# A change to a kernel

A Trainium2 kernel in raw Bass. Each change is traced through the code before it is run; then its result is given, and at the end why.

## The inputs

From the reference program:

~~~python
D_MODEL = 1024
BATCH = 1
SEQ = 512
DEPTH = 2
N_MIXERS = 3
HEAD_DIM = 64
DIFF_HEADS = D_MODEL // (2 * HEAD_DIM)
ATTN_QBLOCK = 128
DIL_HEADS = D_MODEL // HEAD_DIM
DIL_PATTERNS = ((128, 1), (512, 4), (2048, 16))
DIL_QBLOCK = 64
RWKV_HEADS = D_MODEL // HEAD_DIM
DECAY_LORA = 64
AAA_LORA = 64
GATE_LORA = 128
MEM_LEN = 256
XATT_HEADS = 4
D_FF = 2816
CONV_WIDTH = 3
ALPHA = (2 * DEPTH) ** 0.25
BETA = (8 * DEPTH) ** -0.25
LN_EPS = 1e-5
GN_EPS = 64e-5
NEG_INF = -1e30
N_A = len(range(0, DEPTH, N_MIXERS))
N_B = len(range(1, DEPTH, N_MIXERS))
N_C = len(range(2, DEPTH, N_MIXERS))
DEPTH_2 = 1
CHUNK = 64
GLA_HEADS = 4
GLA_DK = 64
GLA_DV = 128
GLA_GATE_RANK = 16
GLA_TAU = 16.0
ATT_HEADS = 8
ATT_DH = 64
IDX_HEADS = 8
IDX_DH = 32
TOPK_MAX = 256
Q_BLOCK = CHUNK
REL_BUCKETS = 32
REL_MAX_DIST = 128
N_GROUPS = 4
EXPERTS_PER_GROUP = 8
N_EXPERTS = N_GROUPS * EXPERTS_PER_GROUP
EXPERT_TOPK = 2
D_EXPERT = 128
EPS = 1e-6
GLA_QK_W = GLA_HEADS * GLA_DK
def setup_inputs(seed=0):
    out = dict(first_inputs(seed))
    for name, value in second_inputs(seed + 1).items():
        if name != "x":
            out[name + "_2"] = value
    return out
def setup_inputs(seed=0):
    import zlib
    import numpy as np
    out = dict(_drawn_inputs(seed))
    spreads = {}
    factors = {'diff_lambda': 5.7,
     'diff_subln': 3.174,
     'ffn_conv_b': 3.189,
     'g_gla_2': 10.674,
     'g_q_2': 8.0,
     'g_k_2': 8.0,
     'b_rg_2': 26.809,
     'b_re_2': 17.576,
     'rel_bias_2': 4.168,
     'g_ffn_2': 2.86}
    for name, (base, spread) in spreads.items():
        noise = np.random.default_rng([zlib.crc32(name.encode()), seed]).standard_normal(out[name].shape)
        drawn = base * np.exp(spread * noise) if base else spread * noise
        out[name] = jnp.asarray(drawn.astype(out[name].dtype))
    for name, factor in factors.items():
        out[name] = (out[name] * factor).astype(out[name].dtype)
    return out
~~~

## The kernel

This version passes the check below. Parts that the changes do not touch are left out, as marked.

~~~python
import math
from contextlib import ExitStack
import numpy as np
import concourse.bass as bass
from concourse import mybir
F32 = mybir.dt.float32
F32R = mybir.dt.float32r
I32 = mybir.dt.int32
ALU = mybir.AluOpType
ACT = mybir.ActivationFunctionType
AX_X = mybir.AxisListType.X
P = 128
T = 512
TT = T // P
D = 1024
KC = D // P
# ... lines 17 to 28 left out
EXPERTS, GROUPS, PER_GROUP = 32, 4, 8
SLOTS = 64
STATIC, SPILL = EXPERTS // 2, 8
# ... lines 32 to 37 stand in the diff
DIFF_SLOPES = [2.0 ** -(h + 1) for h in range(DIFF_H)]
SLOPES = [2.0 ** (-8.0 * (h + 1) / DIL_H) for h in range(DIL_H)]
SPLITS = [256, 256, 512, 512, 16, 512, 512, 512, 256, 32, 8, 1024, 1024]
(C_QA, C_KA, C_VA, C_RA, C_AL, C_QB, C_KB, C_VB, C_QI, C_KI, C_WI, C_GA, C_GB, _) = [
    int(v) for v in np.cumsum([0] + SPLITS)]
R_LNG, R_LNB, R_GMIX, R_GFFN, R_SUBLN, R_GGLA, R_GQ, R_GK = 0, 48, 96, 104, 112, 113, 114, 115
# ... lines 44 to 57 left out
    def at(self):
        return slice(self.base, self.base + 1) if self.reg is None or self.step == 0 else bass.ds(self.v, 1)
def tables():
    f = np.float32
    eye = np.eye(P, dtype=f)
    half = np.zeros((P, P), f)
# ... lines 64 to 67 left out
    idx = np.tile(np.arange(PER_GROUP, dtype=f), 16)
    const = np.concatenate([eye, half, np.full((P, P), 1 / D, f), np.full((P, P), 1 / P, f), later, rep,
                            np.broadcast_to(idx, (P, P))], axis=1)
    p, m = t[:, None], np.arange(ZW)[None, :]
    dist = np.abs(m - ZC - p).astype(f)
    diff_bias = -8 * dist
    u = p - t[None, :]
    near = np.abs(4 * np.tile(u, (1, 7)) + np.repeat(3 - np.arange(7), P)[None, :])
    far = np.abs(u)
    dil_bias = np.concatenate([np.where(near <= 64, -8 * near, MASKED), np.where(far <= 64, -32 * far, MASKED),
                               np.where(far % 4 == 0, -32 * far, MASKED)], axis=1).astype(f)
    inv_slope = np.repeat(1 / np.array(SLOPES).reshape(DIL_H // 2, 2).T, 64, axis=0).astype(f)
    rel = np.arange(-511, 512)
    n = np.abs(rel)
    large = 8 + sum((n >= b).astype(int) for b in (12, 16, 23, 32, 46, 64, 91))
    bucket = np.where(rel > 0, 16, 0) + np.where(n < 8, n, large)
    onehot = (np.arange(32)[:, None] == bucket[None, :]).astype(f) * 8
    onehot = np.concatenate([onehot, np.zeros((32, 1), f)], axis=1)
    e = np.arange(EXPERTS)
    first = e % STATIC * P + e // STATIC * SLOTS
    alike = np.concatenate([first, STATIC * P - SLOTS - first, SLOTS * np.arange(1, 8), np.arange(2 * SPILL),
                            P * np.arange(PAIRS + 1)])
# ... lines 90 to 96 stand in the diff
def program(nc, a, out):
    with ExitStack() as ctx:
        base = (nc.sbuf_base + 31) // 32 * 32
        def at(name, kb, shape, dt=F32):
            return nc.alloc_sbuf_tensor_at(name, shape, dt, offset=base + int(kb * 1024))
        def sem(name):
            return ctx.enter_context(nc.semaphore(name))
        X = at("X", 0, [P, KC, T])
# ... lines 105 to 109 left out
        const = at("const", 96, [P, 7, P])
        ident, half_mean, mean_d, mean_p, later, rep32, idx8 = (const[:, n, :] for n in range(7))
# ... lines 112 to 190 left out
        p_from = at("p_from", 201.75, [P, 2 * TT, PAIRS + 1])
        p_few = at("p_few", 202.5625, [P, 104])
        p_gather = at("p_gather", 203, [P, PAIRS], I32)
        p_scatter = at("p_scatter", 203.09375, [P, PAIRS], I32)
        p_share = at("p_share", 203.1875, [P, PAIRS])
        p_weights = at("p_weights", 203.28125, [P, 2 * SPILL], I32)
        p_junk = at("p_junk", 203.34375, [P, 2, PAIRS])
        p_listed = at("p_listed", 102, [P, 2 * TT, 3, PAIRS])
        p_pair = at("p_pair", 104.5, [P, 2 * TT, PAIRS])
        p_slot = at("p_slot", 203.75, [P, 2 * TT, P])
        x_tok = [at(f"x_tok{n}", kb, [P, D]) for n, kb in enumerate((88, 92, 102, 106))]
        e_rows = at("e_rows", 162, [P, 4, D])
        e_xt = [at(f"e_xt{n}", kb, [P, KC, P]) for n, kb in enumerate((203.75, 110))]
        e_sg = at("e_sg", 12, [P, 2, P])
# ... lines 205 to 213 stand in the diff
        s_z02 = at("s_z02", A0 + 54, [P, 2, T])
        gate_a = at("gate_a", A0 + 38, [P, KC, T])
# ... lines 216 to 223 left out
        ps = ctx.enter_context(nc.psum_tensor("ps", [P, 8, T], F32))
        flat = ps[:, :, :].rearrange("p b n -> p (b n)")
        token_rows = nc.dram_tensor("token_rows", [T, D], F32).ap()
        shares = nc.dram_tensor("shares", [2 * T, D], F32).ap()
        next_values = nc.dram_tensor("next_values", [P, 2, D], F32).ap()
        zscratch = nc.dram_tensor("z_scratch", [8, 1024], F32).ap()
        zcopies = nc.dram_tensor("z_copies", [8, P, 1024], F32).ap()
# ... lines 231 to 254 left out
        raw_in = [sem("raw_in0"), sem("raw_in1")]
        hi_done, lo_done = sem("hi_done"), sem("lo_done")
        chunk_done = sem("chunk_done")
        drained = [sem("drained0"), sem("drained1")]
        rows_landed = [sem(f"rows_landed{n}") for n in range(4)]
        tables_in, p_in, m_in, lam_in, zs_out = (sem(n) for n in ("tables_in", "p_in", "m_in", "lam_in", "zs_out"))
        zc_out, mean_mm, keep_mm = sem("zc_out"), sem("mean_mm"), sem("keep_mm")
        z_line = sem("z_line")
        lam_step = sem("lam_step")
        xh_ready, xl_ready = sem("xh_ready"), sem("xl_ready")
        scaled, sq_done, acc_s_done, acc_q_done = sem("scaled"), sem("sq_done"), sem("acc_s_done"), sem("acc_q_done")
        stat_mm, ln_act, ln_dve = sem("stat_mm"), sem("ln_act"), sem("ln_dve")
        cent, nrm, z_ready = sem("cent"), sem("nrm"), sem("z_ready")
        d_qk, d_scored, d_negm, d_exp, d_rec, d_mix = (sem("d_" + n) for n in ("qk", "scored", "negm", "exp", "rec", "mix"))
        d_half, d_tr, d_ptr, d_pv, d_osb, d_st, d_ln, d_on, d_z = (
            sem("d_" + n) for n in ("half", "tr", "ptr", "pv", "osb", "st", "ln", "on", "z"))
        ah_ready, al_ready = sem("ah_ready"), sem("al_ready")
        lbias_in = sem("lbias_in")
        l_qk, l_scored, l_negm, l_exp, l_rec, l_mix, l_tr, l_ptr, l_pv, l_ah, l_al = (
            sem("l_" + n) for n in ("qk", "scored", "negm", "exp", "rec", "mix", "tr", "ptr", "pv", "ah", "al"))
        mh_done, ml_done = sem("mh_done"), sem("ml_done")
        nv_out, nv_in = m_in, lam_in
        x_qk, x_max, x_negm, x_exp, x_rec, x_mix, x_tr, x_ptr, x_pv, x_ah, x_al = (
            sem("x_" + n) for n in ("qk", "max", "negm", "exp", "rec", "mix", "tr", "ptr", "pv", "ah", "al"))
        sm_done, wi_tr, wi_s, i_qk, i_relu, i_acc, i_cut, i_mask, i_edge = (
            sem(n) for n in ("sm_done", "wi_tr", "wi_s", "i_qk", "i_relu", "i_acc", "i_cut",
                             "i_mask", "i_edge"))
        wa_in, g_mm, g_abs, g_la, g_ex, g_kd, g_state, g_o, g_sq, g_st_mm, g_ln, g_n, g_y, \
            g_hh, g_ll = (sem(n) for n in ("wa_in", "g_mm", "g_abs", "g_la", "g_ex", "g_kd",
                                           "g_state", "g_o", "g_sq", "g_st_mm", "g_ln", "g_n", "g_y", "g_hh",
                                           "g_ll"))
        q_sq, q_mm, q_ln, q_n = (sem("q_" + n) for n in ("sq", "mm", "ln", "n"))
        lines_in = [sem("lines_in0"), sem("lines_in1")]
        gated = sem("gated")
        s_bm, s_qk, s_scored, s_negm, s_exp, s_rec, s_mix, s_tr, s_ptr, s_pv, s_hh, s_ll = (
# ... lines 290 to 303 stand in the diff
        NORM_AT = [(n + 1, 3 * n + 3) for n in range(6)] + [(6, 20), (8, 22)]
# ... lines 305 to 331 left out
            return s_z13[hd][:] if p % 2 else s_z02[:, hd]
# ... lines 333 to 367 stand in the diff
            return ps[:, 6 + p % 2, 0:P]
        def landed(eng, p):
            eng.wait_ge(e_out[p % 4], 16 * (p // 4) + 16)
# ... lines 371 to 378 left out
        def emptied(eng, u):
            eng.wait_ge(drained[slot_of(u)], (u.half() * 2 + 2).v)
        def over(eng, u0, n, body, peel=2):
# ... lines 382 to 385 left out
            if pairs > 1:
                with eng.Fori(0, pairs) as i:
# ... lines 388 to 396 left out
        def _(sp):
# ... lines 398 to 415 left out
            for n in range(4):
                sp.dma_start(X[:, 2 * n:2 * n + 2, :], a["x"][:, 2 * n:2 * n + 2, :]).then_inc(rows_landed[n], 16)
            square(Lin(1), qkv, D)
            sp.dma_start(lamb[:, :, :].rearrange("p a b -> p (a b)"),
                         a["diff_lambda"].rearrange("o a b -> o (a b)").to_broadcast([P, 256])).then_inc(lam_in, 16)
            sp.dma_start(par[:], a["params"]).then_inc(p_in, 16)
            sp.dma_start(const[:], a["const"].rearrange("p (n m) -> p n m", m=P)).then_inc(tables_in, 16)
            sp.dma_start(hot[:], a["onehot"]).then_inc(tables_in, 16)
            sp.dma_start(relb[:], a["rel_bias_2"]).then_inc(tables_in, 16)
            def diff_unit(u):
                square(Lin(u), qkv, u // 3 * UC + u % 3 * D)
            sp.dma_start(d_bias[:], a["diff_bias"]).then_inc(tables_in, 16)
# ... lines 428 to 437 left out
            def after_attention(layer, w_o):
# ... lines 439 to 444 left out
                sp.dma_start(memory_in[:], a["mem"]).then_inc(m_in, 16)
# ... lines 446 to 472 left out
            for n, unit in enumerate(dil_first()):
                dil_load(*unit)
                if n == 1:
                    sp.wait_ge(x_ptr, TT)
                    sp.dma_start(l_bias[:], a["dil_bias"]).then_inc(lbias_in, 16)
                    sp.dma_start(inv_slope, a["inv_slope"]).then_inc(lbias_in, 16)
            next_values_out(1)
            sp.wait_ge(zs_out, 16)
            for h in range(8):
                sp.dma_start(zcopies[h:h + 1, :, :], zscratch[h:h + 1, :].unsqueeze(1).to_broadcast([1, P, 1024])
                             ).then_inc(zc_out, 16)
# ... lines 484 to 494 left out
            sp.dma_start(walpha[64:80, :], a["w_alpha2_2"][0]).then_inc(wa_in, 16)
            sp.dma_start(walpha[80:81, :], a["b_alpha_2"]).then_inc(wa_in, 16)
            sp.dma_start(sm_t[80:81, :], a["one_row"]).then_inc(wa_in, 16)
# ... lines 498 to 501 left out
                square(Lin(U_RA + k), w_in, C_RA + k * UC)
# ... lines 503 to 511 stand in the diff
                for k in range(2):
# ... lines 513 to 521 left out
            sp.wait_ge(zc_out, 16 * 8)
# ... lines 523 to 533 left out
            br_s = a["w_br_att_2"][0].rearrange("(k p) n -> p k n", p=P)
            over(sp, U_BR, KC, lambda u, k: load(
# ... lines 536 to 544 stand in the diff
            statics = [p for p in range(PAIRS) if ORDER[p] < STATIC]
            sp.wait_ge(chunk_done, 2 * U_OUT)
            sp.wait_ge(b_sum, KC)
            expert_weights(statics[0])
            sp.dma_start(m_rb[:, 0:EXPERTS], a["b_re_2"].to_broadcast([P, EXPERTS])).then_inc(route_in, 16)
            sp.dma_start(m_rb[:, EXPERTS:36], a["b_rg_2"].to_broadcast([P, GROUPS])).then_inc(route_in, 16)
# ... lines 551 to 553 left out
            expert_weights(statics[1])
            sp.wait_ge(z_ready, KC * 8)
            sp.dma_start(route[:], a["route"]).then_inc(route_in, 16)
            for t in range(TT):
                sp.wait_ge(r_act, t + 2)
                sp.dma_start(token_rows[t * P:(t + 1) * P, :], e_tok[:, t, :]).then_inc(x_sent, 16)
# ... lines 560 to 578 stand in the diff
        def _(pool):
            def low(u, n=UC):
# ... lines 581 to 612 left out
            pool.wait_ge(p_mm, TT)
            pool.memset(e_rows[:], 0.0).then_inc(cleared, 1)
            pool.wait_ge(cleared, 2)
            pool.wait_ge(x_sent, LINES_BEFORE + 16 * TT)
            pool.wait_ge(placed, 2 * TT + 2)
            def gather(p):
                if p >= 4:
                    pool.wait_ge(e_xtr, p - 3)
                pool.indirect_dma_start(e_rows[:, p % 4, :], None, token_rows,
# ... lines 622 to 634 stand in the diff
                pool.indirect_dma_start(shares,
                                        bass.IndirectOffsetOnAxis(ap=p_scatter[:, ORDER[p]:ORDER[p] + 1], axis=0),
                                        e_y[:, p % 4, :], None, bounds_check=2 * T - 1, oob_is_err=False
                                        ).then_inc(e_out[p % 4], 16)
            def add_to_result(p):
                pool.wait_ge(e_ya, p + 1)
                pool.wait_ge(e_yd, p + 1)
# ... lines 642 to 664 stand in the diff
            pool.wait_ge(y_kept, LINES_BEFORE + 16 * TT)
            for p in range(KEPT, PAIRS):
                add_to_result(p)
            for p in range(PAIRS - 4, PAIRS):
                landed(pool, p)
        @block.scalar
        def _(act):
# ... lines 672 to 680 left out
            def bank(j):
# ... lines 682 to 684 left out
            def copy_half(u, j, dst, func=ACT.Copy, scale=1.0):
                done(u, j)
                act.activation(dst(j), bank(j), func, scale=scale).then_inc(drained[slot_of(u)], 1)
# ... lines 688 to 694 left out
            for c in range(KC):
                act.wait_ge(rows_landed[c // 2], 16)
                act.activation(xh[:, c], X[:, c], ACT.Copy).then_inc(xh_ready, 1)
# ... lines 698 to 702 left out
            act.wait_ge(p_in, 16)
            act.activation(subln8, par[:, 0, R_SUBLN:R_SUBLN + 1], ACT.Copy, scale=1 - LAMBDA_INIT)
            def bias_line():
# ... lines 706 to 709 left out
                act.dma_start(zscratch, zline[:]).then_inc(zs_out, 16)
# ... lines 711 to 773 left out
            for n in range(DIFF_ITEMS + 6):
                if n == TT:
                    act.wait_ge(zs_out, 16)
# ... lines 777 to 877 left out
            def square_one(u, k, n, j):
# ... lines 879 to 881 left out
                act.activation(t2[:, j:j + 1], X[:, c.at(), :], ACT.Square).then_inc(sq_done, 1)
# ... lines 883 to 898 left out
            def memory(layer):
                for b in range(4):
                    act.wait_ge(m_in, 48 * layer + 16)
                    act.activation(mh[:, 2 * b:2 * b + 2, :], memory_in[:, 2 * b:2 * b + 2, :], ACT.Copy
                                   ).then_inc(mh_done, 1)
            def after_attention(layer):
# ... lines 905 to 966 left out
                for part, width in enumerate(HIDDEN_PARTS):
                    def hidden(u, k):
# ... lines 969 to 972 left out
                        act.activation(f_c[:, b], bank(0), ACT.Identity, scale=w1, bias=bias).then_inc(f_cd, 1)
# ... lines 974 to 990 left out
            act.wait_ge(lbias_in, 32)
# ... lines 992 to 1013 left out
            act.activation(wi_row, ps[:, 4, 0:32].rearrange("p (t n) -> p t n", t=TT), ACT.Copy, scale=1 / 16
                           ).then_inc(wi_s, 1)
# ... lines 1016 to 1133 left out
            def gate_raw(u, k, j):
# ... lines 1135 to 1140 left out
                act.activation(dst, bank(j), ACT.Copy).then_inc(drained[slot_of(u)], 1)
            def gate(u, k, halves=range(2)):
                for j in halves:
# ... lines 1144 to 1146 left out
                    act.activation(gate_b[:, 2 * k + j], bank(j), ACT.Sigmoid).then_inc(drained[slot_of(u)], 1)
# ... lines 1148 to 1187 left out
            for t in range(TT):
                act.wait_ge(p_mm, t + 1)
                b = (4, 6, 2, 4)[t]
# ... lines 1191 to 1196 stand in the diff
            x_rows(1)
            act.wait_ge(r_step, 21)
# ... lines 1199 to 1204 left out
            def turned_rows(p):
                act.wait_ge(e_xtr, p + 1)
                if p == 1:
                    act.wait_ge(placed, 2 * TT + 4)
# ... lines 1209 to 1216 left out
            def hidden_copy(p):
                act.wait_ge(e_htr, p + 1)
                if p >= 2:
                    act.wait_ge(e_down, p - 1)
                act.activation(e_ht[:, p % 2], hidden_turn(p), ACT.Copy).then_inc(e_hcopy, 1)
            def result_rows(p):
                act.wait_ge(e_down, p + 1)
                if p >= 4:
                    landed(act, p - 4)
                act.activation(e_y[:, p % 4, 0:T], ps[:, 4], ACT.Copy).then_inc(e_ya, 1)
# ... lines 1227 to 1237 left out
        def _(dve):
            def bank(j):
# ... lines 1240 to 1242 left out
            def own(sem_, value):
                dve.wait_ge(sem_, value.v if isinstance(value, Lin) else value)
# ... lines 1245 to 1247 left out
            for c in range(KC):
                dve.wait_ge(xh_ready, c + 1)
                dve.tensor_tensor(xl[:, c], X[:, c], xh[:, c].bitcast(F32), ALU.subtract).then_inc(xl_ready, 1)
            dve.wait_ge(lam_in, 16)
# ... lines 1252 to 1254 left out
            for n in range(2):
                dve.reduce_sum(lam_s[:, n:n + 1], lamb[:, 2 * n, :], axis=AX_X).then_inc(lam_step, 1)
# ... lines 1257 to 1265 left out
            def diff_score(n):
                h, i, b = n // TT, n % TT, n % 2
                if n == 0:
                    dve.wait_ge(tables_in, 64)
# ... lines 1270 to 1393 left out
            def next_values_copy(half):
                def after(k):
# ... lines 1396 to 1398 left out
                    for j in range(2):
                        done(u, j)
                        dve.tensor_copy(next_v[:, j, k, :], bank(j)[:, 0:UC]).then_inc(drained[slot_of(u)], 1)
                return after
            def norm(n, rms=False, keep=False, values=None):
                event, on_act = NORM_AT[n]
                def centre(c):
                    dve.tensor_tensor(X[:, c], X[:, c], ps[:, MEAN], ALU.subtract).then_inc(cent, 1)
# ... lines 1407 to 1416 left out
                for c in range(KC + 1):
                    if c < KC:
# ... lines 1419 to 1424 left out
                        dve.tensor_tensor(t2[:, c % 2], X[:, c], ps[:, RSTD], ALU.mult).then_inc(nrm, 1)
# ... lines 1426 to 1432 left out
            def after_attention(layer):
# ... lines 1434 to 1492 left out
                for part, width in enumerate(HIDDEN_PARTS):
                    def hidden(u, k):
# ... lines 1495 to 1507 left out
                        dve.tensor_tensor(f_y[:, b], f_g[:, b], bank(1), ALU.mult).then_inc(drained[s], 1)
# ... lines 1509 to 1533 left out
            dve.wait_ge(wi_s, 1)
# ... lines 1535 to 1551 left out
            for i in range(1, TT):
                w = P * (i + 1)
                row = i_m(i, 0, w)
                own(i_edge, i + 2)
                for r in range(ROUNDS):
                    n = (i - 1) * ROUNDS + r
                    own(i_cut, 2 * n)
                    dve.max(m8, row).then_inc(i_cut, 1)
                    own(i_cut, 2 * n + 1)
                    dve.match_replace(row, m8, row, TAKEN).then_inc(i_cut, 1)
                own(i_cut, 2 * i * ROUNDS)
                dve.tensor_scalar(row, row, -2e38, MASKED, ALU.is_gt, ALU.mult).then_inc(i_mask, 1)
# ... lines 1564 to 1599 left out
            for n in range(8):
                if n % 4 == 0:
                    dve.wait_ge(q_ln, 3 + n // 4)
                x, row = ((s_q, R_GQ), (s_k, R_GK))[n // 4]
# ... lines 1604 to 1651 left out
            dve.wait_ge(route_in, CLEARED)
            dve.memset(p_run[:], 0.0).then_inc(placed, 1)
# ... lines 1654 to 1688 left out
            row, pairs_up, slot = p_few[:, 64:72], p_few[:, 72:80], p_few[:, 80:88]
# ... lines 1690 to 1730 left out
            dve.wait_ge(p_mm, TT + 1)
# ... lines 1732 to 1763 left out
            dve.tensor_reduce(row, p_rows[:].rearrange("p c t e -> p (c t) e"), AX_X, ALU.add).then_inc(p_step, 1)
            own(p_step, 13)
            dve.tensor_tensor(p_from[:], row.unsqueeze(2).to_broadcast([P, 2 * TT, PAIRS + 1]),
                              pair_row.unsqueeze(1).to_broadcast([P, 2 * TT, PAIRS + 1]), ALU.is_ge).then_inc(p_step, 1)
            own(p_step, 14)
            dve.tensor_reduce(pairs_up, p_from[:], AX_X, ALU.add).then_inc(p_step, 1)
            dve.tensor_tensor(p_pair[:], p_from[:, :, 0:PAIRS], p_from[:, :, 1:PAIRS + 1], ALU.subtract).then_inc(p_step, 1)
# ... lines 1771 to 1778 left out
            for n in range(2 * TT):
                dve.tensor_scalar(p_slot[:, n], places, slot[:, n:n + 1], None, ALU.is_equal).then_inc(placed, 1)
# ... lines 1781 to 1786 left out
            dve.wait_ge(p_mm, TT + 2)
            own(p_step, 20)
            listed_rows(0, p_gather[:], no_token).then_inc(placed, 1)
            listed_rows(1, p_scatter[:], no_share).then_inc(placed, 1)
# ... lines 1791 to 1799 left out
            dve.tensor_scalar(p_weights[:], spill_of, float(P), own_row, ALU.mult, ALU.add).then_inc(placed, 1)
# ... lines 1801 to 1805 left out
            def hidden_product(p):
# ... lines 1807 to 1809 left out
                dve.scalar_tensor_tensor(out=e_hid[:, p % 2], in0=hidden_bank(p)[:, P:2 * P],
                                         scalar=p_share[:, ORDER[p]:ORDER[p] + 1], in1=e_sg[:, p % 2],
                                         op0=ALU.mult, op1=ALU.mult).then_inc(e_prod, 1)
            def result_rows(p):
                dve.wait_ge(e_down, p + 1)
                if p >= 4:
                    landed(dve, p - 4)
                dve.tensor_copy(e_y[:, p % 4, T:D], ps[:, 5]).then_inc(e_yd, 1)
# ... lines 1818 to 1823 stand in the diff
                if p < PAIRS:
                    hidden_product(p)
                if p + 1 < PAIRS:
                    turned_rows(p + 1)
# ... lines 1828 to 1838 stand in the diff
                pe.wait_ge(lo_done, (u + 1).v)
                return slot_of(u)
            def free(u, j):
                if u.base >= 1:
                    before = u + -1
                    pe.wait_ge(drained[slot_of(before)], (before.half() * 2 + (j + 1)).v)
            def flip(dst, src):
                return pe.transpose(dst, src, ident)
# ... lines 1847 to 1958 left out
            def differential(ready):
# ... lines 1960 to 1962 left out
                pe.wait_ge(tables_in, 64)
# ... lines 1964 to 2013 left out
            def dil_step(n, units):
                dil_scores(n)
                for q in range(TT):
                    if units:
                        u, _, _, group = units[0]
# ... lines 2019 to 2021 left out
                for u, _, _, group in units[1:]:
# ... lines 2023 to 2026 left out
            def dilated(ready):
                for unit, (u, _, _, group) in enumerate(dil_first()):
# ... lines 2029 to 2034 left out
                for n, (pg, j) in enumerate(DIL_STEPS):
                    dil_step(n, dil_units(pg, j))
                for n in range(len(DIL_STEPS) - 2, len(DIL_STEPS)):
# ... lines 2038 to 2043 stand in the diff
                pe.matmul(ps[:, MEAN], mean_d, acc_s[:, 0], start=True, stop=False)
                pe.wait_ge(acc_q_done, KC * n + KC)
                pe.matmul(ps[:, SQUARE], mean_d, acc_q[:], start=True, stop=False)
                pe.wait_ge(drained[last % 2], last // 2 * 2 + 2)
                pe.matmul(ps[:, MEAN], mean_d, X[:, KC - 1], start=False, stop=True).then_inc(mean_mm, 1)
# ... lines 2049 to 2053 left out
            def after_attention(layer):
# ... lines 2055 to 2114 left out
                over(pe, U_MO[layer], 4, lambda u, k: columns(
                    u, ah, al, ready=(lambda kc: pe.wait_ge(x_al, KC * layer + kc + 1)) if k.base == 0 else None))
# ... lines 2117 to 2122 stand in the diff
                    over(pe, u0, width, lambda u, k: columns(u, xh, xl, ready=first if k.base == 0 else None))
                    over(pe, u0 + width, 4, lambda u, k: columns(
                        u, ah, al, kcs=width,
                        ready=(lambda kc: pe.wait_ge(f_hl, f0 + kc + 1)) if k.base == 0 else None))
                    u0, f0 = u0 + width + 4, f0 + width
# ... lines 2128 to 2133 stand in the diff
            after_attention(1)
            def square_stats():
# ... lines 2136 to 2138 left out
                pe.matmul(ps[:, SQUARE], mean_d, t2[:, 1], start=False, stop=True).then_inc(stat_mm, 1)
            for c in range(KC):
# ... lines 2141 to 2146 stand in the diff
            free(Lin(U_SM), 1)
            pe.matmul(ps[:, 1], rep32[0:32, :], sm_t[0:32, :], start=True, stop=True
                      ).then_inc(chunk_done, 1)
            for t in range(TT):
                tr = pe.transpose(ps[:, 4, t * 8:(t + 1) * 8], sm_t[32:40, t * P:(t + 1) * P], ident[32:40, 32:40])
# ... lines 2152 to 2161 left out
            pe.wait_ge(wi_s, 1)
# ... lines 2163 to 2175 left out
            pe.wait_ge(wa_in, 48)
# ... lines 2177 to 2283 left out
            def branch(u, k):
                s = begin(u)
                for j, (hi, lo) in enumerate(((gh, gl), (sh, sl))):
# ... lines 2287 to 2291 left out
                    mm.then_inc(chunk_done, 1)
            over(pe, U_BR, KC, branch)
# ... lines 2294 to 2299 stand in the diff
                if t == 3:
                    pe.wait_ge(r_act, 2)
                for c in range(KC):
                    tr = flip(ps[:, b + c // 4, c % 4 * P:(c % 4 + 1) * P], e_z[:, c, t * P:(t + 1) * P])
                tr.then_inc(p_mm, 1)
# ... lines 2305 to 2307 left out
            for t in range(TT):
                if t == 0:
                    free(Lin(U_RT), 1)
                tr = pe.transpose(ps[:, 1, t * 36:(t + 1) * 36], rt_t[:, t * P:(t + 1) * P],
                                  ident[0:36, 0:36])
# ... lines 2313 to 2315 left out
            def x_flip(t):
                b = (6, 2, 4, 6)[t]
                pe.wait_ge(r_act, (3, 4, 5)[t] if t < 3 else 5)
                if t == 3:
                    pe.wait_ge(x_row, 1)
                for c in range(KC):
                    tr = flip(ps[:, b + c // 4, c % 4 * P:(c % 4 + 1) * P], X[:, c, t * P:(t + 1) * P])
                tr.then_inc(x_turn, 1)
            x_flip(0)
            x_flip(1)
# ... lines 2326 to 2332 left out
            pe.matmul(ranks(1, TT - 1), route[:, 0:P], p_any[:, 1:TT], start=False, stop=False)
# ... lines 2334 to 2346 stand in the diff
                    pe.wait_ge(x_row, 2)
                else:
# ... lines 2349 to 2353 left out
            def hidden(p):
# ... lines 2355 to 2361 left out
                for c in range(KC):
                    for half in range(2):
                        to = slice(SLOTS * half, SLOTS * half + SLOTS)
                        mm = pe.matmul(hidden_bank(p)[to], e_xt[p % 2][:, c, to],
                                       weights_of(p, half)[:, c * 2 * P:(c + 1) * 2 * P],
                                       start=c == 0, stop=c == KC - 1)
                mm.then_inc(e_hmm, 1)
            def hidden_flip(p):
                pe.wait_ge(e_prod, p + 1)
                if p < 2:
                    pe.wait_ge(x_row, TT)
# ... lines 2373 to 2375 left out
            def down(p):
# ... lines 2377 to 2386 left out
                mm.then_inc(e_down, 1)
# ... lines 2388 to 2403 left out
def parameters(inputs):
    par = np.zeros((P, 3, P), np.float32)
    for row, name in ((R_LNG, "ln_g"), (R_LNB, "ln_b"), (R_GMIX, "g_mix_2"), (R_GFFN, "g_ffn_2"),
                      (R_SUBLN, "diff_subln"), (R_GGLA, "g_gla_2")):
        rows = inputs[name].reshape(-1, P)
        par[:, 0, row:row + rows.shape[0]] = rows.T
    for row, name in ((R_GQ, "g_q_2"), (R_GK, "g_k_2")):
        par[:, 0, row] = np.tile(inputs[name].reshape(-1), 2)
    for layer in range(LAYERS):
        par[:, 1 + layer, 0:R_CONVB] = inputs["ffn_conv_w"][layer].reshape(-1, P).T
        par[:, 1 + layer, R_CONVB:R_CONVB + FF // P] = inputs["ffn_conv_b"][layer].reshape(-1, P).T
    return par
def expert_rows(inputs):
    gate, up = (inputs[name][0].reshape(EXPERTS, KC, P, P).transpose(0, 2, 1, 3) for name in ("w_gate_2", "w_up_2"))
    both = np.stack([gate, up], axis=3).reshape(EXPERTS * P, 2 * D)
    return np.ascontiguousarray(np.concatenate([both, inputs["w_down_2"][0].reshape(EXPERTS * P, D)], axis=1))
def kernel(**inputs):
# ... lines 2421 to 2423 left out
    host = {name: np.ascontiguousarray(inputs[name]) for name in _INS}
# ... lines 2425 to 2428 left out
    host["w_experts"] = expert_rows(inputs)
    arrays, aps = {}, {}
# ... lines 2431 to 2437 stand in the diff
~~~

## The check

Each version is built for the chip and then run in the instruction-level simulator with its race detector on. The run must end, and the outputs must be finite and agree with the reference within bounds. A version can fail by a data race, a semaphore race, a deadlock, NaN or inf, wrong values, a read of memory that it has not written, or a refusal by the build. The simulator fills memory that was never written with NaN and refuses most reads of bytes that still belong to an earlier tile.

## Change 1, to the kernel above

~~~diff
--- before.py
+++ after.py
@@ -32,6 +32,7 @@
 PAIRS = STATIC + SPILL
 ROUTE = 2 * P + 2 * EXPERTS + 23 + 16 + PAIRS + 1 + 2 * PAIRS + 1
 TOPK = 128
+KEEP_WARM = 5
 ZW = 7 * P
 ZC = 3 * P
 DILW = 7 * P + 2 * P
@@ -90,7 +91,7 @@
     tokens = t[:, None] + 1 + P * np.arange(TT)[None, :]
     route = np.concatenate([(t[:, None] < t[None, :]).astype(f), np.broadcast_to(t - P, (P, P)),
                             np.broadcast_to(alike, (P, len(alike))), tokens, tokens, tokens, tokens + T,
-                            T + 1 + t[:, None] + P * (np.arange(PAIRS) * 2 // STATIC % 2)[None, :],
+                            np.repeat(T + 1 + t[:, None], PAIRS, axis=1),
                             np.repeat(2 * T + 1 + t[:, None], PAIRS, axis=1), t[:, None]], axis=1).astype(f)
     return {"one_row": np.ones((1, T), f), "zeros": np.zeros((P, D), f), "const": const, "route": route, "diff_bias": diff_bias.astype(f), "dil_bias": dil_bias,
             "inv_slope": inv_slope, "onehot": onehot}
@@ -205,9 +206,9 @@
         e_hid = at("e_hid", 13, [P, 2, P])
         e_ht = at("e_ht", 14, [P, 2, P])
         e_y = at("e_y", 178, [P, 4, D])
-        e_sum = [at(f"e_sum{n}", kb, [P, D]) for n, kb in enumerate((0, 4, 8, 194, 198, 64, 68, 72))]
-        e_w = [at(f"e_w{n}", kb, [P, 3 * D]) for n, kb in enumerate((114, 126, 138, 150, 16, 28, 40, 52))]
-        e_ws = [at(f"e_ws{n}", kb, [P, 3 * D]) for n, kb in enumerate((64, 76))]
+        e_sum = [at(f"e_sum{n}", kb, [P, D]) for n, kb in enumerate((40, 44, 48, 52, 56, 60, 64, 68))]
+        e_w = [at(f"e_w{n}", kb, [P, 3 * D]) for n, kb in enumerate((114, 126, 138, 150, 16, 28, 0))]
+        e_ws = [at(f"e_ws{n}", kb, [P, 3 * D]) for n, kb in enumerate((40, 52, 64, 76))]
         s_e012 = at("s_e012", 102, [P, 3, 2, T])
         s_e3 = at("s_e3", A0 + 4, [P, 2, T])
         s_pt = at("s_pt", A0, [P, 2, T])
@@ -290,14 +291,14 @@
             sem("s_" + n) for n in ("bm", "qk", "scored", "negm", "exp", "rec", "mix", "tr", "ptr", "pv", "hh", "ll"))
         b_sum = sem("b_sum")
         route_in, r_step, r_act, p_mm, p_step = (sem(n) for n in ("route_in", "r_step", "r_act", "p_mm", "p_step"))
-        e_in = [tables_in, p_in, lam_in, zc_out, wa_in, zs_out, lbias_in, m_in]
-        spill_in = sem("spill_in")
+        e_in = [tables_in, p_in, lam_in, zc_out, wa_in, zs_out, lbias_in]
+        spill_in = [sem("spill_in0"), sem("spill_in1")]
         x_turn, x_row = (sem(n) for n in ("x_turn", "x_row"))
         x_sent, y_kept, cleared = lines_in[0], lines_in[1], sm_done
         e_got, e_out = [sem(f"e_got{n}") for n in range(4)], [sem(f"e_out{n}") for n in range(4)]
         e_xtr, e_xa, e_xd, e_hmm, e_silu, e_prod, e_htr, e_hcopy, e_down, e_ya, e_yd = (
             sem("e_" + n) for n in ("xtr", "xa", "xd", "hmm", "silu", "prod", "htr", "hcopy", "down", "ya", "yd"))
-        placed, y_all = (sem(n) for n in ("placed", "y_all"))
+        placed, y_all = sem("placed"), wi_s
         y_sum = i_mask
         y_in = rows_landed
         f_cd, f_left, f_gd, f_hh, f_hl = (sem("f_" + n) for n in ("c", "left", "g", "hh", "hl"))
@@ -333,35 +334,35 @@
         def i_m(i, a, b):
             row = P * (i * (i + 1) // 2)
             return i_mask_of[:, row + a:row + b]
-        LAST = 6
+        LAST = 4
         static_pairs = [n // 2 + STATIC // 2 * (n % 2) for n in range(STATIC)]
         ORDER, taken = [], [0, 0]
-        for kind in "SSOSSOSOSOSOSOSOSO" + "S" * LAST:
+        for kind in "SSO" * 3 + "SO" * 5 + "S" * (LAST + 1):
             of = kind == "O"
             ORDER.append(STATIC + taken[1] if of else static_pairs[taken[0]])
             taken[of] += 1
         KEPT = PAIRS - LAST
         RING = len(e_w)
-        WEIGHTS_BEFORE = (64, 16, 32, 16 * 8, 48, 16, 32, 64)
-        LINES_BEFORE, ROWS_BEFORE = 64, 16
-        CLEARED = 16 * (2 * TT + 2 + 3)
+        WEIGHTS_BEFORE = (64, 16, 32, 16 * 8, 48, 16, 32)
+        LINES_BEFORE, ROWS_BEFORE, TURNED_BEFORE = 64, 16, 1
+        CLEARED = 16 * (2 * TT + 3)
         def kin(p):
             return [q for q in range(p) if (ORDER[q] < STATIC) == (ORDER[p] < STATIC)]
         def weights_of(p, half):
             if ORDER[p] >= STATIC:
-                return e_ws[half]
+                return e_ws[(2 * len(kin(p)) + half) % len(e_ws)]
             return e_w[(2 * len(kin(p)) + half) % RING]
         def weights_in(eng, p):
             if ORDER[p] >= STATIC:
-                eng.wait_ge(spill_in, 32 * len(kin(p)) + 32)
+                eng.wait_ge(spill_in[len(kin(p)) % 2], 32 * (len(kin(p)) // 2) + 32)
                 return
             for half in range(2):
                 v = 2 * len(kin(p)) + half
                 eng.wait_ge(e_in[v % RING], WEIGHTS_BEFORE[v % RING] + 16 * (v // RING) + 16)
-        def ring_free(eng, p):
-            depth = 1 if ORDER[p] >= STATIC else RING // 2
-            if len(kin(p)) >= depth:
-                eng.wait_ge(e_down, kin(p)[-depth] + 1)
+        def ring_free(eng, p, half):
+            before = 2 * len(kin(p)) + half - (len(e_ws) if ORDER[p] >= STATIC else RING)
+            if before >= 0:
+                eng.wait_ge(e_down, kin(p)[before // 2] + 1)
         def hidden_bank(p):
             return ps[:, p % 2, 0:2 * P]
         def hidden_turn(p):
@@ -503,9 +504,6 @@
             def clear_rows(n):
                 if n < 2 * TT:
                     sp.dma_start(shares[n * P:(n + 1) * P, :], a["zeros"]).then_inc(route_in, 16)
-                elif n < 2 * TT + 2:
-                    row = T + (n - 2 * TT) * P
-                    sp.dma_start(out[row:row + P, :], a["zeros"]).then_inc(route_in, 16)
             for n in range(4):
                 clear_rows(n)
             for n, (u, col) in enumerate(((U_QB, C_QB), (U_KB, C_KB), (U_VB, C_VB))):
@@ -536,9 +534,9 @@
                 u, (lambda s: raw[:, s, 0:4, 0:P], br_g[:, :, bass.ds((k * P).v, P)]),
                 (lambda s: raw[:, s, 4:8, 0:P], br_s[:, :, bass.ds((k * P).v, P)])))
             over(sp, U_OUT, 4, lambda u, k: square(u, a["w_out_2"][0], (k * UC).v))
-            def expert_weights(p):
-                ring_free(sp, p)
-                for half in range(2):
+            def expert_weights(p, halves=range(2)):
+                for half in halves:
+                    ring_free(sp, p, half)
                     expert = ORDER[p] + STATIC * half
                     sp.dma_start(weights_of(p, half)[:], a["w_experts"][expert * P:(expert + 1) * P, :],
                                  max_dma_last_dim=4096).then_inc(e_in[(2 * len(kin(p)) + half) % RING], 16)
@@ -560,19 +558,22 @@
             sp.wait_ge(chunk_done, 2 * U_RT + 1)
             expert_weights(statics[2])
             sp.wait_ge(e_got[0], 16)
-            for p in statics[3:]:
+            sp.wait_ge(x_turn, TT)
+            for p in statics[3:-1]:
                 expert_weights(p)
-            def kept_shares(t, pick, n):
-                sp.dma_start(e_sum[n][:], shares[pick * T + t * P:pick * T + (t + 1) * P, :]).then_inc(y_in[t], 16)
-            sp.wait_ge(x_turn, TT)
-            sp.wait_ge(placed, 2 * TT + 2)
+            expert_weights(statics[-1], (0,))
             for p in range(KEPT - 4, KEPT):
                 landed(sp, p)
             for t in range(TT):
                 for pick in range(2):
-                    kept_shares(t, pick, 2 * t + pick)
+                    sp.dma_start(e_sum[2 * t + pick][:], shares[pick * T + t * P:pick * T + (t + 1) * P, :]
+                                 ).then_inc(y_in[t], 16)
+            expert_weights(statics[-1], (1,))
             for t in range(TT):
-                sp.wait_ge(y_all, t + 1)
+                if t < 2:
+                    sp.wait_ge(y_all, TURNED_BEFORE + t + 1)
+                else:
+                    sp.wait_ge(y_sum, TT + 2 + 2 * (t - 1))
                 sp.dma_start(out[t * P:(t + 1) * P, :], x_tok[t][:]).then_inc(y_kept, 16)
             sp.wait_ge(y_kept, LINES_BEFORE + 16 * TT)
         @block.gpsimd
@@ -622,13 +623,13 @@
                                         bass.IndirectOffsetOnAxis(ap=p_gather[:, ORDER[p]:ORDER[p] + 1], axis=0),
                                         bounds_check=T - 1, oob_is_err=False).then_inc(e_got[p % 4], 16)
             def spilled_weights(p):
-                ring_free(pool, p)
                 for half in range(2):
+                    ring_free(pool, p, half)
                     j = 2 * (ORDER[p] - STATIC) + half
-                    pool.indirect_dma_start(e_ws[half][:], None, a["w_experts"],
+                    pool.indirect_dma_start(weights_of(p, half)[:], None, a["w_experts"],
                                             bass.IndirectOffsetOnAxis(ap=p_weights[:, j:j + 1], axis=0),
                                             bounds_check=EXPERTS * P - 1, oob_is_err=False
-                                            ).then_inc(spill_in, 16)
+                                            ).then_inc(spill_in[len(kin(p)) % 2], 16)
             def scatter(p):
                 pool.wait_ge(e_ya, p + 1)
                 pool.wait_ge(e_yd, p + 1)
@@ -642,23 +643,25 @@
                 if p >= KEPT + 2:
                     landed(pool, p - 2)
                 pool.indirect_dma_start(out, bass.IndirectOffsetOnAxis(ap=p_gather[:, ORDER[p]:ORDER[p] + 1], axis=0),
-                                        e_y[:, p % 4, :], None, compute_op=ALU.add).then_inc(e_out[p % 4], 16)
+                                        e_y[:, p % 4, :], None, bounds_check=T - 1, oob_is_err=False,
+                                        compute_op=ALU.add).then_inc(e_out[p % 4], 16)
+            spills = [p for p in range(PAIRS) if ORDER[p] >= STATIC]
             for p in range(3):
                 gather(p)
             pool.wait_ge(placed, 2 * TT + 4)
             pool.wait_ge(chunk_done, 2 * U_RT + 1)
-            spills = [p for p in range(PAIRS) if ORDER[p] >= STATIC]
             spilled_weights(spills[0])
-            for p in range(KEPT + 1):
-                gather(p + 3)
-                if p >= 1:
-                    scatter(p - 1)
-                if p - 1 in spills[:-1]:
-                    spilled_weights(spills[spills.index(p - 1) + 1])
-            for p in range(KEPT + 4, PAIRS):
-                gather(p)
+            gather(3)
+            spilled_weights(spills[1])
+            gather(4)
+            for p in range(KEPT):
+                if p + 5 < PAIRS:
+                    gather(p + 5)
+                scatter(p)
+                if p in spills[:-2]:
+                    spilled_weights(spills[spills.index(p) + 2])
             pool.drain()
-            for t in range(TT):
+            for t in range(2):
                 pool.wait_ge(y_sum, TT + t + 1)
                 pool.wait_ge(x_row, t + 1)
                 pool.tensor_tensor(x_tok[t][:], x_tok[t][:], e_sum[2 * t][:], ALU.add).then_inc(y_all, 1)
@@ -1191,6 +1194,8 @@
                 act.activation(e_tok[:, t, :], ps[:, b:b + 2].rearrange("p b n -> p (b n)"), ACT.Copy).then_inc(r_act, 1)
             def x_rows(t):
                 act.wait_ge(x_turn, t + 1)
+                if t == 2:
+                    act.wait_ge(p_mm, TT + 2)
                 b = (6, 2, 4, 6)[t]
                 act.activation(x_tok[t][:], ps[:, b:b + 2].rearrange("p b n -> p (b n)"), ACT.Copy).then_inc(x_row, 1)
             x_rows(0)
@@ -1818,6 +1823,10 @@
             def both_shares(t):
                 dve.wait_ge(y_in[t], ROWS_BEFORE + 32)
                 dve.tensor_tensor(e_sum[2 * t][:], e_sum[2 * t][:], e_sum[2 * t + 1][:], ALU.add).then_inc(y_sum, 1)
+                if t >= 2:
+                    dve.wait_ge(x_row, t + 1)
+                    own(y_sum, TT + 2 + 2 * (t - 2) + 1)
+                    dve.tensor_tensor(x_tok[t][:], x_tok[t][:], e_sum[2 * t][:], ALU.add).then_inc(y_sum, 1)
             turned_rows(0)
             own(p_step, 23)
             for p in range(PAIRS + 1):
@@ -1828,11 +1837,8 @@
                 if p >= 1:
                     result_rows(p - 1)
                 if p == KEPT + 2:
-                    both_shares(0)
-                    both_shares(1)
-                if p == KEPT + 3:
-                    both_shares(2)
-                    both_shares(3)
+                    for t in range(TT):
+                        both_shares(t)
         @block.tensor
         def _(pe):
             def begin(u):
@@ -2038,6 +2044,9 @@
                     for turn in range(3):
                         dil_flip(n, turn)
                     dil_mix(n)
+            def keep_warm(bank, n):
+                for _ in range(n):
+                    pe.matmul(ps[:, bank], ident, const[:, 0:TT, :].rearrange("p n m -> p (n m)"), start=True, stop=True)
             def stats(n):
                 last = (U_WO, U_MO, (U_FF[0] + 30, U_FF[1] + 30))[n % 3][n // 3] + 3
                 pe.wait_ge(acc_s_done, KC * n + KC)
@@ -2117,6 +2126,8 @@
                 stats(n0 + 1)
                 if layer == 0:
                     next_value_rows(0)
+                else:
+                    keep_warm(0, 6)
                 u0, f0 = U_FF[layer], FF // P * layer
                 for part, width in enumerate(HIDDEN_PARTS):
                     first = split_ready(n0 + 2) if part == 0 else None
@@ -2128,6 +2139,8 @@
                 stats(n0 + 2)
                 if layer == 0:
                     next_value_rows(1)
+                else:
+                    keep_warm(0, 6)
             differential(split_ready(0))
             after_attention(0)
             dilated(split_ready(3))
@@ -2141,6 +2154,7 @@
                 pe.wait_ge(sq_done, KC * 6 + c + 1)
                 pe.matmul(ps[:, 5], mean_d, zz[:, c % 2], start=c == 0, stop=c == KC - 1
                           ).then_inc(keep_mm, 1)
+            keep_warm(0, 4)
             columns(Lin(U_QI), xh, xl, ready=split_ready(6))
             columns(Lin(U_SM), xh, xl, count=1)
             pe.wait_ge(sm_done, 1)
@@ -2294,6 +2308,7 @@
             first = split_ready(MIXED)
             over(pe, U_OUT, 4, lambda u, k: columns(u, xh, xl, ready=first if k.base == 0 else None))
             square_stats()
+            keep_warm(0, 3)
             columns(Lin(U_RT), xh, xl, ready=split_ready(8), count=1)
             def tokens_first(t):
                 b = (4, 6, 2, 4)[t]
@@ -2334,13 +2349,15 @@
             for k in range(1, TT):
                 mm = pe.matmul(ranks(k + 1, TT - k), ones[:], of_tile(k, TT - k), start=False, stop=k == TT - 1)
             mm.then_inc(p_mm, 1)
+            x_flip(2)
+            x_flip(3)
             for n in range(2 * TT):
                 pe.wait_ge(placed, n + 2)
                 mm = pe.matmul(ps[:, 0, 2 * P:2 * P + 3 * PAIRS], p_slot[:, n], p_listed[:, n].rearrange("p k n -> p (k n)"),
                                start=n == 0, stop=n == 2 * TT - 1)
             mm.then_inc(p_mm, 1)
-            x_flip(2)
-            x_flip(3)
+            for n in range(KEEP_WARM):
+                pe.matmul(ps[:, 1], ident, const[:, 0:TT, :].rearrange("p n m -> p (n m)"), start=True, stop=True)
             def rows_flip(p):
                 pe.wait_ge(e_got[p % 4], 16 * (p // 4) + 16)
                 if p == 0:
@@ -2431,7 +2448,7 @@
     for name, value in host.items():
         arrays[f"in_{name}"] = value
         aps[name] = nc.dram_tensor(f"in_{name}", value.shape, mybir.dt.from_np(value.dtype), kind="ExternalInput").ap()
-    out = nc.dram_tensor("out", (T + 2 * P, D), F32, kind="ExternalOutput").ap()
+    out = nc.dram_tensor("out", (T, D), F32, kind="ExternalOutput").ap()
     program(nc, aps, out)
     result = run_bass_kernel_spmd(nc, [arrays], core_ids=[0])
-    return result.results[0]["out"][0:T].reshape(1, T, D)
+    return result.results[0]["out"].reshape(1, T, D)
~~~

### Trace

1. The diff in order.
- `KEEP_WARM = 5` is new, and the empty-slot column of `route` becomes `T+1+t` for every pair.
- `e_sum` moves to 40..72 KiB. `e_w` has 7 slots (the last at 0). `e_ws` has 4 slots at 40..88.
- `e_in` loses `m_in`, `spill_in` becomes two semaphores, and `y_all` becomes `wi_s`.
- `LAST`=4, with a new `ORDER`, `TURNED_BEFORE`, `CLEARED`, `weights_of`, `weights_in` and a per-half `ring_free`.
- The clears of `out` rows T.. go away. `expert_weights` takes halves.
- SP waits on `x_turn` earlier, and splits the last load around the share loads.
- Pool runs its gathers one further ahead, and the adds into `out` gain a bounds check.
- ACT gains a `p_mm` wait, and DVE takes the sums of tiles 2 and 3.
- PE gains warming matmuls in banks 0 and 1, and `x_flip(2)`, `x_flip(3)` move up. `out` becomes (T, D).

2. `ORDER`: "SSO"*3 + "SO"*5 + "S"*5 has 6+5+5=16 S and 3+5=8 O, 24 in all. Spills stand at 2,5,8,10,12,14,16,18. KEPT=20, so the last four (20..23) are static pairs 6,14,7,15. No spill goes into the unkept tail.

3. Static ring: does any load overwrite weights still in use? Load v uses slot v%7. v=7 has before=0 and waits for `e_down` of position 0. v=30 has before=23, which is S11 at position 19, so `e_down`≥20. v=31 has before=24, which is S12 at position 20, so ≥21. The wait names the exact earlier owner. Semaphores: v=7 on `tables_in` waits for 64+16+16, and v=6 on `lbias_in` for 32+16, which agrees with its two loads. One load per semaphore is in flight, because `e_down` follows the wait on the earlier load.

4. Slot 6 lies at 0..12 KiB, inside X. Its first load is v=6, in `statics[3:-1]`, after `sp.wait_ge(x_turn, TT)`. The four `x_flip`s are the last printed readers of X. `e_sg`, `e_hid` and `e_ht` begin at 12, clear of it.

5. Spill ring: spill s takes slots 2s%4 and 2s%4+1, and semaphore s%2. Spill 2 (position 8) waits for `e_down` of position 2; its target is 64, while spill 0 used 32 on the same semaphore. Spill 7 wants 32*3+32=128, four loads of 32. Is 40..64 free when spill 0 is loaded? The old static load there followed `chunk_done` and `e_got[0]`. Pool has itself passed what gather 0 waited for (`p_mm`, `x_sent`, `placed`), and then waits for `placed` 12 and `chunk_done`. The old conditions other than the landing of the rows are kept.

6. `e_sum` shares 40..72 with `e_ws`. SP loads it after `landed` for 16..19. Scatter 19 waits for `e_ya` 20, hence `e_down` 20, past the last spill at 18. All four slots of `e_out` are covered, so every kept scatter has landed before `shares` is read.

7. Pool order: can gather(p+5) before scatter(p) lock up? gather(5) waits for `e_xtr` 2, which is rows_flip(1), needing gather 1 and the earlier turned copies. It needs no scatter 0. At p=18, gather 23 waits for `e_xtr` 20, rows 19. The PE loop's order is left out; DVE's has `turned_rows(p + 1)` before `result_rows(p)`, which suits this. Weights of spill 8 follow scatter 2, and those of 18 follow scatter 14; neither is needed by an earlier step in the chain. Gathers 5..23 come from p=0..18, so none is lost.

8. SP tail: `landed(19)` needs S11, whose loads v=22,23 come earlier. DVE at p=22 waits for `y_in`, after `result_rows(21)`; the share loads depend on positions up to 19 only. Half 1 of S15 follows them and needs `e_down` 21. No cycle appears.

9. Counts of `y_sum`: the base is TT=4 by the old pool wait. Tiles 0 and 1 bring 5 and 6. Tile 2 brings 7, `own` waits for 7, and the sum brings 8; SP waits for 4+2+2=8. Tile 3 gives 9, then 10; SP waits for 10. `y_all`=`wi_s` stands at 1 after ACT's single increment, Pool brings 2 and 3, and SP waits for 2 and 3. The earlier `wi_s` waits for 1 precede Pool's increments through the routing chain.

10. `x_flip(2)` now precedes the slot matmuls, while `x_tok[2]` at 102..106 covers `p_listed` and `p_pair`. Could ACT overwrite them early? The new `act.wait_ge(p_mm, TT + 2)` holds the copy until the last slot matmul. Banks: flip 2 takes 4 and 5 after `r_act` 5, and flip 3 takes 6 and 7 after `x_row` 1. ACT raises `r_act` 5 and `x_row` 1 before it comes to that new wait, so PE does not wait in a circle. The bank of `ranks` is left out; slot columns beginning at 2P in bank 0 leave room for it there, but this is not shown.

11. Warming matmuls: ident is 128x128, the moving operand is 512 fp32, and the output is one bank, within the Trainium skill's one-bank limit for a matmul. `const` is loaded before `tables_in` 64. Is bank 0 still being read? `stats` ends behind `pe.wait_ge(drained[last % 2], last // 2 * 2 + 2)`, so the last unit is drained. MEAN and SQUARE are written before that wait, so they are likely not unit banks 0 or 1. The call before `U_QI` follows stats(5) with no printed unit between. Before `U_RT`, the last square `t2[:, 1]` needs X chunk 7, which comes after the last unit's drains; the wait itself is left out.

12. The five in bank 1 follow the slot matmuls, so `placed` 9 has been reached. DVE made `p_slot` from routing values that came through bank 1, so those reads are past. `hidden(1)` restarts the bank later on the same engine. `listed_rows` reads bank 0, not bank 1.

13. Adds into `out`: empty slots become rows ≥T, dropped by `bounds_check=T - 1, oob_is_err=False`. The scatter to `shares` and the gather already drop in this way. Neighbours 20 and 21 hold experts 6,22 and 14,30, of different groups; if a token's two experts come from one group, they share no token. Same-group neighbours wait for `landed(pool, p - 2)`. All rows below T are written by SP before `y_kept` is met.

14. `CLEARED`: 8 clears plus 3 loads gives 11*16=176, which fits. Any other wait on `route_in` would stand in left-out lines.

15. No fault was found. The riskiest access is the reuse of 40..72 KiB by `e_sum`, closed by the `landed` waits, with the bank 1 warming next. The forecast is a pass; left-out waits and banks keep some doubt.

Verdict before the run: it passes the check (chance of passing: 82 in 100).

### Result

The version passed the check. It also gave the right result on a Trainium2 chip.

## Why change 1 passed

A near version failed with a data race:

~~~text
RaceCondition: Single-core race (core 0)
WRITE(e_w6_172) without proper synchronization with prior op READ(X_49) which is PE instruction #11651, but this WRITE is only synchronized with PE instructions through #11650. The current op is SDMA packets on HWDGE queue of SP (qSPDynamicHW) engines 0,1,2,3,4,5,6,7,8,9,10,11,12,13,14,15 (#439 on engine 0).
Prior Instruction I-21379 :  PE Matmult out=[dt.float32@ps_set+512:[[4096, 128], [1, 512]]] in=[dt.float32@X_49_set:[[4096, 128], [1, 512]], dt.float32@const_55_set:[[896, 128], [1, 128]]] start_tensor_calc=True stop_tensor_calc=True tile_size=(128, 128) tile_position=(0, 0) 
[cut]
~~~

From that version to this one:

~~~diff
--- before.py
+++ after.py
@@ -2358,5 +2358,5 @@
             mm.then_inc(p_mm, 1)
             for n in range(KEEP_WARM):
-                pe.matmul(ps[:, 1], ident, X[:, n % KC], start=True, stop=True)
+                pe.matmul(ps[:, 1], ident, const[:, 0:TT, :].rearrange("p n m -> p (n m)"), start=True, stop=True)
             def rows_flip(p):
                 pe.wait_ge(e_got[p % 4], 16 * (p // 4) + 16)
~~~

The new seventh static slot, `e_w` at offset 0, is 12 KiB long. It covers X chunks 0 to 5, each 2 KiB. SP loads it in `for p in statics[3:-1]`, after `sp.wait_ge(e_got[0], 16)` and `sp.wait_ge(x_turn, TT)`. Both waits cover PE work up to a point: `x_turn` covers the four flips. `e_got[0]` comes from a gather behind `placed` 10, which DVE raises after `dve.wait_ge(p_mm, TT + 2)`, so it covers the last slot matmul. The `KEEP_WARM` matmuls come after that one and carry no increment.

The near version had them read `X[:, n % KC]`. Its message names PE #11651, a matmul into `ps_set+512` (bank 1) reading X from its start, thus n=0. It says the `e_w6` write is synchronized only through #11650, likely that last slot matmul. Chunks 0 to 4 all lie under the load.

The passing line reads `const[:, 0:TT, :]`, 2 KiB from 96 KiB, away from slot 6. Then the flips are the last printed readers of X, and the waits suffice. The rule, from the message, is that a write must be ordered after every earlier read of its bytes, so a wait on an earlier PE instruction does not cover a later one.

The trace in hindsight. The forecast was right. Step 4 decided it: "The four `x_flip`s are the last printed readers of X", which holds only because the warming matmuls read `const`. Step 15 ranked other accesses as riskier, yet step 4's reason closes the real one. `x_turn` is not the sole guard there: `e_got[0]` also orders the load after the flips.



Steps 7, 10, 11, 13 and 14 rested in part on left-out lines and said so or made a condition of it. Step 9 took its base of 4 from the old wait. Step 12 took the bank read by `listed_rows` without its definition being printed. The pass settles these doubts for the simulator run, and the chip run gave the right result.

To carry over. When a buffer is reused for a DMA load and matmuls without an increment are added near its last readers, list every operand they read, and check that the load's waits cover the last matmul that touches those bytes.
